# A change to a kernel

A Trainium2 kernel in Tile. Each change is traced through the code before it is run; then its result is given, and at the end why.

## The inputs

From the reference program:

~~~python
D_MODEL = 1024
BATCH = 1
SEQ = 512
DEPTH = 4
N_MIXERS = 3
CHUNK = 64
NORM_EPS = 1e-6
RET_HEADS = 4
RET_QK_DIM = D_MODEL // RET_HEADS
RET_V_DIM = 2 * D_MODEL // RET_HEADS
RET_IN = 2 * RET_HEADS * RET_QK_DIM + 2 * RET_HEADS * RET_V_DIM
ROPE_BASE = 10000.0
CONV_WIDTH = 31
GLA_HEADS = 4
GLA_K_DIM = D_MODEL // 2 // GLA_HEADS
GLA_V_DIM = D_MODEL // GLA_HEADS
GLA_IN = 2 * GLA_HEADS * GLA_K_DIM + 2 * GLA_HEADS * GLA_V_DIM
GLA_GATE_RANK = 16
GLA_GATE_NORMALIZER = 16.0
D_FF = 4 * D_MODEL
N_RET = (DEPTH + 2) // 3
N_CONV = (DEPTH + 1) // 3
N_GLA = DEPTH // 3
F32 = jnp.float32
kernel_name = "hybrid_retention_conformer_gla_encoder"
~~~

The reference program's inputs, by name, type and shape:

~~~text
x: float32 [1, 512, 1024]
positions: int32 [1, 512]
norm_gains: float32 [4, 4, 1024]
ret_w_in: float32 [2, 1024, 6144]
ret_decay_logit: float32 [2, 2, 4]
ret_w_out: float32 [2, 2048, 1024]
conv_w_in: float32 [1, 1024, 2048]
conv_b_in: float32 [1, 2048]
conv_w_dw: float32 [1, 31, 1024]
conv_b_dw: float32 [1, 1024]
conv_ln_gain: float32 [1, 1024]
conv_ln_bias: float32 [1, 1024]
conv_w_out: float32 [1, 1024, 1024]
conv_b_out: float32 [1, 1024]
gla_w_in: float32 [1, 1024, 3072]
gla_gate_w1: float32 [1, 2, 1024, 16]
gla_gate_w2: float32 [1, 2, 16, 512]
gla_gate_b: float32 [1, 2, 512]
gla_norm_gain: float32 [1, 256]
gla_w_out: float32 [1, 1024, 1024]
mlp_w_up: float32 [4, 1024, 4096]
mlp_w_down: float32 [4, 4096, 1024]
~~~

## The kernel

This version passes the check below. Parts that the changes do not touch are left out, as marked.

~~~python
from contextlib import ExitStack
import numpy as np
import concourse.bass as bass
import concourse.tile as tile
from concourse import mybir
from concourse._compat import with_exitstack
F32 = mybir.dt.float32
F32R = mybir.dt.float32r
I32 = mybir.dt.int32
U8 = mybir.dt.uint8
AF = mybir.ActivationFunctionType
# ... lines 12 to 17 stand in the diff
D = 1024
KD = D // P
DEPTH = 4
EPS = 1e-6
HEADS = 4
CW = 31
PAD = CW // 2
TP = T + 2 * PAD
HALVES = ((0, T // 2), (T // 2, T))
# ... lines 27 to 33 left out
_cols("gain", DEPTH * 4 * KD)
# ... lines 35 to 40 left out
_cols("gla_gate_b", 2 * HEADS)
_cols("gla_norm_gain", 2)
_cols("decay", 2 * 2 * HEADS)
_cols("inv_freq", 1)
INV_2PI = "0.15915494309189533576888376337251436203445964574046"
def _pieces(n):
    from fractions import Fraction
    rest = Fraction(INV_2PI)
    out = []
    for _ in range(n):
        e = 0
        while rest * Fraction(2) ** e < 2048:
            e += 1
        top = int(rest * Fraction(2) ** e)
        out.append(float(Fraction(top) / Fraction(2) ** e))
        rest -= Fraction(top) / Fraction(2) ** e
    return out
TURN = _pieces(5)
MAGIC = 12582912.0
# ... lines 60 to 73 stand in the diff
        K = self.K
        nc = K.nc
        i = self.loaded
# ... lines 77 to 87 stand in the diff
        while len(self.ready) < 1 + ahead and self.loaded < self.n:
# ... lines 89 to 106 stand in the diff
        self.acc = K.rp.tile([P, T], F32, name="acc", tag="acc", bufs=2)
        self.seen = {}
    def add(self, src, c, square=True, scale=1.0):
        K = self.K
        nc = K.nc
        a, b = c
        first = [h for h in HALVES if a <= h[0] and h[1] <= b and not self.seen.get(h)]
        if square:
            if first:
                nc.scalar.activation(self.acc[:, a:b], src, AF.Square, scale=scale)
            else:
                t = K.tmp()
                nc.scalar.activation(t[:, a:b], src, AF.Square, scale=scale)
                nc.vector.tensor_tensor(self.acc[:, a:b], self.acc[:, a:b], t[:, a:b], ALU.add)
        else:
            if first:
                nc.scalar.activation(self.acc[:, a:b], src, AF.Copy)
            else:
                nc.vector.tensor_tensor(self.acc[:, a:b], self.acc[:, a:b], src, ALU.add)
# ... lines 126 to 128 left out
    def mean(self, c):
        K = self.K
        a, b = c
        ps = K.st()
        K.nc.tensor.matmul(ps[:, a:b], lhsT=self.ones, rhs=self.acc[:, a:b], start=True, stop=True)
        return ps
class Close:
    def __init__(self, K, layer, which, nxt):
        self.K, self.layer, self.which, self.nxt = K, layer, which, nxt
# ... lines 138 to 143 left out
    def first(self, n, ps):
        self.K.nc.scalar.activation(self.y(n), ps, AF.Copy)
    def add(self, n, ps, c=(0, T)):
# ... lines 147 to 153 left out
    def half(self, c):
        K, nc = self.K, self.K.nc
        a, b = c
        if self.r is None:
            self.r = K.rp.tile([P, T], F32, name="ro", tag="ro", bufs=1)
            if self.nxt is not None:
                K.X = K.new_x()
        K.rsqrt(self.r, self.sum.mean(c), c)
        ts = {}
        with K.tc.manual_schedule(engines={DVE}):
            for k in range(KD + 2):
                if k < KD:
                    ts[k] = K.tmp()
                    nc.vector.scalar_tensor_tensor(ts[k][:, a:b], self.ys[k][:, a:b], K.gain(self.layer, self.which, k), self.r[:, a:b], ALU.mult, ALU.mult)
                if 1 <= k <= KD:
                    hk = K.h[k - 1][:, a:b]
                    nc.vector.tensor_tensor(hk, hk, ts[k - 1][:, a:b], ALU.add)
                    if self.nxt is None:
                        nc.sync.dma_start(K.out[(k - 1) * P:k * P, a:b], hk)
                    else:
                        K.split_hi(K.X[k - 1], hk, c, K.gain(*self.nxt, k - 1))
                if k >= 2 and self.nxt is not None:
                    K.split_lo(K.X[k - 2], K.h[k - 2][:, a:b], c, K.gain(*self.nxt, k - 2))
class Kern:
    def __init__(self, ctx, tc, xT, pos, cst, wst, out):
# ... lines 179 to 181 left out
        self.wbufs = 6
        pool = lambda n, **k: ctx.enter_context(tc.tile_pool(name=n, bufs=1, **k))
        self.cp = pool("cp")
        self.wp = pool("wp")
        self.hp = pool("hp")
        self.tp = pool("tp")
        self.rp = pool("rp")
        self.pp = pool("pp", space=PSUM)
# ... lines 190 to 201 stand in the diff
        def const(name, v, w=P):
            t = self.cp.tile([P, w], F32, name=name)
            nc.vector.memset(t, v)
            return t
        self.ones = {n: const(f"ones{n}", 1.0 / n) for n in (D, 512)}
        self.eps = const("eps", EPS, 1)
        self.onecol = const("onecol", 1.0 / P, 1)
    def after(self, us, fn):
        self.later.append([us, fn])
    def tick(self, us):
        for e in self.later:
            e[0] -= us
        while self.later and self.later[0][0] <= 0:
            self.later.pop(0)[1]()
    def flush(self):
        while self.later:
            self.later.pop(0)[1]()
    def col(self, name, i=0):
        c = _COLS[name] + i
        return self.cst[:, c:c + 1]
    def gain(self, layer, which, i):
        return self.col("gain", (layer * 4 + which) * KD + i)
    def tmp(self):
        return self.tp.tile([P, T], F32, name="tmp", tag="tmp", bufs=6)
    def ps(self):
        return self.pp.tile([P, T], F32, name="ps", tag="ps", bufs=7)
    def st(self):
        return self.pp.tile([P, T], F32, name="st", tag="st", bufs=1)
    def pair(self, pool, tag, bufs, w=T):
        hi = pool.tile([P, w], F32R, name=f"{tag}h", tag=tag, bufs=bufs)
        lo = pool.tile([P, w], F32R, name=f"{tag}l", tag=tag, bufs=bufs)
        return hi, lo
    def split_hi(self, pr, src, c=(0, T), scale=None):
        hi = pr[0][:, c[0]:c[1]]
        if scale is None:
            self.nc.scalar.activation(hi, src, AF.Copy)
        else:
            self.nc.scalar.activation(hi, src, AF.Identity, scale=scale)
    def split_lo(self, pr, src, c=(0, T), scale=None):
        hi, lo = pr[0][:, c[0]:c[1]].bitcast(F32), pr[1][:, c[0]:c[1]]
        if scale is None:
            self.nc.vector.tensor_tensor(lo, src, hi, ALU.subtract)
        else:
            self.nc.vector.scalar_tensor_tensor(lo, src, scale, hi, ALU.mult, ALU.subtract)
    def split(self, pr, src, c=(0, T), scale=None):
        self.split_hi(pr, src, c, scale)
        self.split_lo(pr, src, c, scale)
# ... lines 249 to 254 left out
    def rsqrt(self, out, ms, c=(0, T), seed=None):
        nc = self.nc
        a, b = c
        y = self.tmp()
        z = self.tmp()
        nc.scalar.activation(y[:, a:b], ms[:, a:b], AF.Abs_reciprocal_sqrt, bias=self.eps)
        nc.vector.scalar_tensor_tensor(z[:, a:b], ms[:, a:b], self.eps, y[:, a:b], ALU.add, ALU.mult)
        nc.vector.scalar_tensor_tensor(z[:, a:b], z[:, a:b], -0.5, y[:, a:b], ALU.mult, ALU.mult)
        nc.vector.scalar_tensor_tensor(out[:, a:b], z[:, a:b], 1.5, y[:, a:b], ALU.add, ALU.mult)
    def cut(self, X, c):
        return X[0][:, c[0]:c[1]], X[1][:, c[0]:c[1]]
    def new_x(self):
        return [self.pair(self.hp, "x", 2 * KD) for _ in range(KD)]
# ... lines 268 to 274 stand in the diff
        s = Sums(self, self.ones[D])
        self.r = self.rp.tile([P, T], F32, name="rx", tag="rx", bufs=1)
        for k in range(KD):
            s.add(self.h[k], (0, T))
        def finish():
            self.rsqrt(self.r, s.mean((0, T)))
            then()
        self.after(us, finish)
    def lead(self, n, evac, then=None):
        pan = self.W.group(n)
        pss = [self.ps() for _ in range(n)]
        for c in HALVES:
            for k in range(KD):
                for i in range(n):
                    self.mm3(pss[i][:, c[0]:c[1]], pan[i].blk(k), self.cut(self.X[k], c), k == 0, k == KD - 1)
            self.flush()
        self.W.fill(self.wbufs - n)
        def rest():
            if then is not None:
                then()
            for i in range(n):
                evac(i, pss[i], (0, T))
        self.norm(1.5, rest)
    def proj(self, X=None, ks=KD):
        X = self.X if X is None else X
        p = self.W.next()
        ps = self.ps()
        for k in range(ks):
            self.mm3(ps, p.blk(k), X[k], k == 0, k == ks - 1)
        return ps
    def trail(self, tiles, evac, close):
        for c in HALVES:
            for blocks, X, n in tiles:
                ps = self.ps()
                for k in range(len(X)):
# ... lines 310 to 321 stand in the diff
                    lo, hi = c
                    t = self.tmp()
                    nc.vector.scalar_tensor_tensor(t[:, lo:hi], ps[:, lo:hi], 0.0, self.r[:, lo:hi], ALU.max, ALU.mult)
                    nc.scalar.activation(t[:, lo:hi], t[:, lo:hi], AF.Square)
                    self.split(act[n], t[:, lo:hi], c)
                n0 = 0
                if b == 0:
                    n0 = 4
                    self.lead(n0, up)
                for n in range(n0, KD):
                    up(n, self.proj(), (0, T))
                def down(n, ps, c):
                    if b == 0:
                        close.first(n, ps)
                    else:
                        close.add(n, ps, c)
                n1 = KD - 4 if b == FB - 1 else KD
                for n in range(n1):
                    down(n, self.proj(act), (0, T))
                    if b == FB - 1:
                        close.done(n)
                if n1 < KD:
                    pan = self.W.group(4, 4)
                    self.trail([([pan[i].blk(k) for k in range(KD)], act, n1 + i) for i in range(4)], down, close)
# ... lines 346 to 389 left out
    def retention(self, layer, j, close):
        nc = self.nc
        with self.tc.tile_pool(name="ret", bufs=1) as rp:
# ... lines 393 to 409 left out
            dist = rp.tile([P, EW], F32, name="dist")
            disti = rp.tile([P, EW], I32, name="disti", tag="E", bufs=1)
            nc.gpsimd.iota(disti, pattern=[[1, EW]], base=-384, channel_multiplier=-1)
            nc.gpsimd.tensor_copy(dist, disti)
            rcol = rp.tile([P, HEADS], F32, name="rcol")
            def tokens():
                st = self.st()
                for t in range(T // P):
                    nc.tensor.matmul(st[:, t:t + 1], lhsT=self.r[:, t * P:(t + 1) * P], rhs=self.onecol, start=True, stop=True)
                nc.vector.tensor_copy(rcol, st[:, :HEADS])
            def turn():
                if layer == 0:
                    self.angles(rp, "po", 8, cr, sr)
                nc.vector.tensor_tensor(cr, cr, self.r, ALU.mult)
                nc.vector.tensor_tensor(sr, sr, self.r, ALU.mult)
            def values(h):
                pan = self.W.group(4)
                v = []
                pss = [self.ps() for _ in range(4)]
                for half in ((0, 1), (2, 3)):
                    for k in range(KD):
                        wb = pan[k // 2].blk(k % 2, T)
                        for t in half:
                            self.mm3(pss[t], self.cut(self.X[k], (t * P, (t + 1) * P)), wb, k == 0, k == KD - 1)
                    if h == 0:
                        self.flush()
                def rest():
                    for t in range(4):
                        v.append(self.pair(rp, "v", 8))
# ... lines 439 to 445 stand in the diff
            def rotated():
                out = []
                for _ in range(2):
                    pa, pb = self.proj(), self.proj()
                    for p1, p2, op in ((pa, pb, ALU.subtract), (pb, pa, ALU.add)):
                        t1, t2 = self.tmp(), self.tmp()
# ... lines 452 to 454 left out
                        o = self.pair(rp, "qk", 8)
                        self.split(o, t1)
                        out.append(o)
                return out[:2], out[2:]
            def gates():
                g = []
                for f in range(4):
                    ps = self.proj()
                    g.append(rp.tile([P, T], F32, name="o", tag="o", bufs=4))
                    nc.vector.tensor_tensor(g[f], ps, self.r, ALU.mult)
                    nc.scalar.activation(g[f], g[f], AF.Silu)
                return g
            def gated(o):
                og = []
                for f in range(4):
                    ps = self.proj()
                    t = self.tmp()
                    nc.vector.tensor_tensor(t, ps, self.r, ALU.mult)
                    nc.scalar.activation(t, t, AF.Silu)
                    nc.vector.tensor_tensor(o[f], o[f], t, ALU.mult)
                    og.append(self.pair(rp, "po", 8))
                    self.split(og[f], o[f])
                return og
            def decay(h):
                E = rp.tile([P, EW], F32, name="E", tag="E", bufs=1)
# ... lines 480 to 483 left out
            def scores(q, k, E):
                ps4 = []
                for s in range(4):
                    ps = self.ps()
                    for i in range(2):
                        self.mm3(ps, self.cut(k[i], (s * P, (s + 1) * P)), q[i], i == 0, i == 1)
                    ps4.append(ps)
                pr = []
                for s in range(4):
                    t = self.tmp()
                    o = 384 - s * P
                    nc.vector.scalar_tensor_tensor(t, ps4[s], 1.0 / 16.0, E[:, o:o + T], ALU.mult, ALU.mult)
                    p = self.pair(rp, "po", 8)
                    self.split(p, t)
                    pr.append(p)
                return pr
            def attend(v, pr, g=None):
# ... lines 501 to 506 left out
                for f in range(4):
                    s2.add(pss[f], (0, T))
                    if g is None:
                        o.append(rp.tile([P, T], F32, name="o", tag="o", bufs=4))
                        nc.scalar.activation(o[f], pss[f], AF.Copy)
                    else:
                        o.append(g[f])
                        nc.vector.tensor_tensor(o[f], pss[f], g[f], ALU.mult)
                og = []
                def finish():
                    ro = self.rp.tile([P, T], F32, name="ro", tag="ro", bufs=1)
                    self.rsqrt(ro, s2.mean((0, T)))
                    for f in range(4):
                        nc.vector.tensor_tensor(o[f], o[f], ro, ALU.mult)
                        if g is not None:
                            og.append(self.pair(rp, "po", 8))
                            self.split(og[f], o[f])
                self.after(3.0, finish)
                return o if g is None else og
            def project(h, og):
                for m in range(4):
                    p = self.W.next()
                    for i in range(2):
                        ps = self.ps()
                        for k in range(4):
                            self.mm3(ps, p.blk(4 * i + k), og[k], k == 0, k == 3)
                        if h == 0:
                            close.first(2 * m + i, ps)
# ... lines 535 to 540 stand in the diff
                q, k = rotated()
                if h == 0:
                    g = gates()
                else:
# ... lines 545 to 557 stand in the diff
                msum = Sums(self, self.ones[D])
                ident = cp.tile([P, P], F32, name="ident")
                nc.gpsimd.memset(ident, 1.0)
                nc.gpsimd.affine_select(ident, ident, pattern=[[-1, P]], compare_op=ALU.is_equal, fill=0.0, base=0, channel_multiplier=1)
                def inp(n, ps, c):
                    i, gate = n // 2, n % 2 == 0
                    lo, hi = c
                    t = self.tmp()
                    nc.vector.tensor_tensor(t[:, lo:hi], ps[:, lo:hi], self.r[:, lo:hi], ALU.mult)
                    if gate:
                        if i not in sg:
                            sg[i] = cp.tile([P, T], F32, name="sg", tag="sg", bufs=2)
                        nc.scalar.activation(sg[i][:, lo:hi], t[:, lo:hi], AF.Sigmoid, bias=self.col("conv_b_in", KD + i))
                    else:
# ... lines 572 to 575 left out
                        nc.vector.scalar_tensor_tensor(hc[i][:, PAD + lo:PAD + hi], t[:, lo:hi], self.col("conv_b_in", i), sg[i][:, lo:hi], ALU.add, ALU.mult)
                whi = cp.tile([P, KD * CW], F32R, name="wdh")
                wlo = cp.tile([P, KD * CW], F32, name="wdl")
                wall = self.cst[:, _COLS["conv_w_dw"]:_COLS["conv_w_dw"] + KD * CW]
                nc.vector.tensor_copy(whi, wall)
                nc.vector.tensor_tensor(wlo, wall, whi.bitcast(F32), ALU.subtract)
# ... lines 582 to 590 left out
                def diag_taps(i):
                    npe, _ = self.taps[i]
# ... lines 593 to 605 left out
                        o = co[i] if n == 0 else cp.tile([P, T], F32, name="pr", tag="pr", bufs=3)
# ... lines 607 to 666 left out
            with self.tc.tile_pool(name="outp", bufs=1) as zp:
# ... lines 668 to 670 left out
                for c in HALVES:
                    lo, hi = c
                    mean = msum.mean(c)
                    nc.scalar.activation(mu[:, lo:hi], mean[:, lo:hi], AF.Copy)
                    nc.scalar.activation(var[:, lo:hi], mean[:, lo:hi], AF.Square)
                    sq = vsum.mean(c)
                    nc.vector.tensor_tensor(var[:, lo:hi], sq[:, lo:hi], var[:, lo:hi], ALU.subtract)
                    self.rsqrt(rs, var, c)
                    for i in range(KD):
                        z = co[i][:, lo:hi]
                        nc.vector.tensor_tensor(z, z, mu[:, lo:hi], ALU.subtract)
                        nc.vector.tensor_tensor(z, z, rs[:, lo:hi], ALU.mult)
                        nc.scalar.activation(z, z, AF.Silu, scale=self.col("conv_ln_gain", i), bias=self.col("conv_ln_bias", i))
                        self.split(Z[i], z, c)
                def outp(n, ps, c):
                    lo, hi = c
                    nc.vector.tensor_scalar(close.y(n)[:, lo:hi], ps[:, lo:hi], self.col("conv_b_out", n), None, ALU.add)
                pan = self.W.group(4)
                pss = [self.ps() for _ in range(4)]
                for c in HALVES:
                    for k in range(KD):
                        for i in range(4):
                            self.mm3(pss[i][:, c[0]:c[1]], pan[i].blk(k), self.cut(Z[k], c), k == 0, k == KD - 1)
                for i in range(4):
                    outp(i, pss[i], (0, T))
                    close.done(i)
                pan = self.W.group(4, 4)
                self.trail([([pan[i].blk(k) for k in range(KD)], Z, 4 + i) for i in range(4)], outp, close)
    def gla(self, layer, close):
        nc = self.nc
# ... lines 701 to 707 stand in the diff
            nc.gpsimd.iota(diff, pattern=[[-1, P]], base=0, channel_multiplier=1)
            later = gp.tile([P, P], U8, name="later")
            nc.gpsimd.tensor_scalar(later, diff, 0, None, ALU.is_gt)
            rcol = gp.tile([P, NB], F32, name="rcol")
            def tokens():
                st = self.st()
                for t in range(NB):
                    nc.tensor.matmul(st[:, t:t + 1], lhsT=self.r[:, t * P:(t + 1) * P], rhs=self.onecol, start=True, stop=True)
                nc.vector.tensor_copy(rcol, st[:, :NB])
            u1 = self.pair(gp, "og", 8)
            q, k = [None] * HEADS, [None] * HEADS
            def plain(dst, ps, c, scale, tag, bufs):
                lo, hi = c
                if dst[0][dst[1]] is None:
                    dst[0][dst[1]] = gp.tile([P, T], F32, name=tag, tag=tag, bufs=bufs)
                t = dst[0][dst[1]]
                if scale is None:
                    nc.vector.tensor_tensor(t[:, lo:hi], ps[:, lo:hi], self.r[:, lo:hi], ALU.mult)
                else:
                    nc.vector.scalar_tensor_tensor(t[:, lo:hi], ps[:, lo:hi], scale, self.r[:, lo:hi], ALU.mult, ALU.mult)
                return t
            SC = float(P) ** -0.5
            def first(i, ps, c):
                if i == 0:
                    t = self.tmp()
                    nc.vector.tensor_tensor(t[:, c[0]:c[1]], ps[:, c[0]:c[1]], self.r[:, c[0]:c[1]], ALU.mult)
                    self.split(u1, t[:, c[0]:c[1]], c)
                elif i == 1:
                    plain((q, 0), ps, c, SC, "q", 1)
# ... lines 737 to 761 stand in the diff
                out = {}
                for d in range(2):
                    c, tot = cum[h, d]
                    D = gp.tile([P, NB + 1], F32, name="D", tag="D", bufs=2)
                    nc.scalar.activation(D[:, :NB], tot, AF.Exp, scale=G16)
                    nc.vector.tensor_tensor(D[:, NB:], D[:, 1:2], D[:, 2:3], ALU.mult)
                    mid = gp.tile([P, NB], F32, name="mid", tag="mid", bufs=2)
                    nc.vector.tensor_copy(mid, c[:, P // 2 - 1::P])
                    df = self.tmp()
                    nc.vector.tensor_tensor(blocks(df), blocks(c), mid.unsqueeze(2).to_broadcast([P, NB, P]), ALU.subtract)
                    e1, e2 = self.tmp(), self.tmp()
                    sgn = 1.0 if d == 0 else -1.0
                    nc.scalar.activation(e1, df, AF.Exp, scale=sgn * G16)
                    nc.scalar.activation(e2, df, AF.Exp, scale=-sgn * G16)
                    qd = gp.tile([P, T], F32, name="qd", tag="qd", bufs=2)
                    kd = gp.tile([P, T], F32, name="kd", tag="kd", bufs=2)
                    nc.vector.tensor_tensor(qd, q[h], e1, ALU.mult)
                    nc.vector.tensor_tensor(kd, k[h], e2, ALU.mult)
                    far, near = self.tmp(), self.tmp()
                    nc.vector.tensor_tensor(blocks(far[:, :3 * P]), tot[:, :3].unsqueeze(2).to_broadcast([P, 3, P]), blocks(c[:, :3 * P]), ALU.subtract)
                    nc.scalar.activation(far[:, :3 * P], far[:, :3 * P], AF.Exp, scale=G16)
                    nc.scalar.activation(near[:, :3 * P], c[:, P:], AF.Exp, scale=G16)
                    ks = gp.tile([P, 3 * P], F32, name="ks", tag="ks", bufs=2)
                    qs = gp.tile([P, 6 * P], F32, name="qs", tag="qs", bufs=2)
                    mul = lambda o, a, b: nc.vector.tensor_tensor(o, a, b, ALU.mult)
                    scl = lambda lo, i: nc.vector.tensor_scalar(qs[:, lo * P:(lo + 1) * P], qs[:, lo * P:(lo + 1) * P], D[:, i:i + 1], None, ALU.mult)
                    if d == 0:
                        mul(ks, k[h][:, :3 * P], far[:, :3 * P])
                        mul(qs[:, :3 * P], q[h][:, P:], near[:, :3 * P])
# ... lines 791 to 801 left out
            def scores(dec):
                mm = nc.tensor.matmul
                (qdf, kdf, qsf, ksf), (qdb, kdb, qsb, ksb) = dec[0], dec[1]
                blk = lambda t, i: t[:, i * P:(i + 1) * P]
                pd = self.ps()
                for s in range(NB):
                    mm(blk(pd, s), lhsT=blk(kdb, s), rhs=blk(qdb, s), start=True, stop=True)
                pr = []
                for s in range(NB):
                    ps = self.ps()
                    mm(blk(ps, s), lhsT=blk(kdf, s), rhs=blk(qdf, s), start=True, stop=True)
                    if s < 3:
                        a, n = ((0, 3), (3, 2), (5, 1))[s]
                        mm(ps[:, (s + 1) * P:], lhsT=blk(ksf, s), rhs=qsf[:, a * P:(a + n) * P], start=True, stop=True)
                    if s > 0:
                        a, n = ((5, 1), (3, 2), (0, 3))[s - 1]
                        mm(ps[:, :s * P], lhsT=blk(ksb, s - 1), rhs=qsb[:, a * P:(a + n) * P], start=True, stop=True)
                    t = self.tmp()
                    nc.scalar.activation(t, ps, AF.Copy)
                    nc.vector.copy_predicated(blk(t, s), later, blk(pd, s))
                    p = self.pair(gp, "p", 4)
                    self.split(p, t)
                    pr.append(p)
                return pr
            def values():
                pan = self.W.group(2)
                v = []
                for half in ((0, 1), (2, 3)):
                    pss = {t: self.ps() for t in half}
                    for kk in range(KD):
                        wb = pan[kk // 4].blk(kk % 4, 2 * P)
                        for t in half:
                            self.mm3(pss[t][:, :2 * P], self.cut(self.X[kk], (t * P, (t + 1) * P)), wb, kk == 0, kk == KD - 1)
                    for t in half:
                        o = self.pair(gp, "v", 8, 2 * P)
                        self.split(o, pss[t][:, :2 * P], (0, 2 * P), rcol[:, t:t + 1])
                        v.append(o)
                return v
            def attend(v, pr, g=None):
# ... lines 841 to 846 left out
                for f in range(2):
                    s2.add(pss[f], (0, T), scale=2.0)
                    if g is None:
                        o.append(gp.tile([P, T], F32, name="o", tag="o", bufs=2))
# ... lines 851 to 863 left out
                self.after(3.0, finish)
                return o if g is None else og
            def gates():
                g = []
                for f in range(2):
                    ps = self.proj()
                    g.append(gp.tile([P, T], F32, name="o", tag="o", bufs=2))
                    nc.vector.tensor_tensor(g[f], ps, self.r, ALU.mult)
                    nc.scalar.activation(g[f], g[f], AF.Silu)
                return g
            def gated(o):
                og = []
                for f in range(2):
                    ps = self.proj()
                    t = self.tmp()
                    nc.vector.tensor_tensor(t, ps, self.r, ALU.mult)
                    nc.scalar.activation(t, t, AF.Silu)
                    nc.vector.tensor_tensor(o[f], o[f], t, ALU.mult)
                    og.append(self.pair(gp, "og", 8))
                    self.split(og[f], o[f])
                return og
            def project(h, og):
                for m in range(2):
                    p = self.W.next()
                    for i in range(4):
                        ps = self.ps()
                        for kk in range(2):
                            self.mm3(ps, p.blk(2 * i + kk), og[kk], kk == 0, kk == 1)
                        if h == 0:
# ... lines 893 to 919 stand in the diff
                tiles.append((b, ogs[-2] + ogs[-1], n))
# ... lines 921 to 927 stand in the diff
            close = self.close(layer, 1, (layer, 2))
            if kind == 0:
                self.retention(layer, j, close)
            elif kind == 1:
                self.conv(layer, close)
            else:
                self.gla(layer, close)
            self.mlp(self.close(layer, 3, (layer + 1, 0) if layer + 1 < DEPTH else None))
        self.flush()
@with_exitstack
def kernel_body(ctx: ExitStack, tc: tile.TileContext, xT: bass.AP, pos: bass.AP, cst: bass.AP, wst: bass.AP, out: bass.AP):
    Kern(ctx, tc, xT, pos, cst, wst, out).run()
def _feat(W, n):
    return W[:, n * P:(n + 1) * P].reshape(KD, P, P).transpose(1, 0, 2).reshape(P, 8 * P)
def _retention_panels(w_in, w_out):
    qk, vd = D, 2 * D
    def values(h):
        c = 2 * qk + h * T
        return [w_in[2 * i * P:2 * (i + 1) * P, c:c + T].reshape(2, P, T).transpose(1, 0, 2).reshape(P, 8 * P) for i in range(4)]
    def heads(h):
        return [_feat(w_in[:, o:o + qk], 2 * h + i) for o in (0, qk) for i in range(2)]
    def gates(h, fs):
        return [_feat(w_in[:, 2 * qk + vd:], 4 * h + f) for f in fs]
    def outs(h, ms):
        r = w_out[h * T:(h + 1) * T]
        return [r[:, 2 * m * P:2 * (m + 1) * P].reshape(4, P, 2, P).transpose(1, 2, 0, 3).reshape(P, 8 * P) for m in ms]
    out = []
    for h in range(HEADS):
        out += values(h) + heads(h)
        if h > 0:
            out += outs(h - 1, range(4))
        out += gates(h, range(4))
    return out + outs(HEADS - 1, range(4))
# ... lines 961 to 965 left out
def _gla_panels(w_in, w1, w2, w_out):
# ... lines 967 to 974 left out
    k = lambda h: _feat(w_in[:, kd:], h)
    g = lambda i: _feat(w_in[:, 2 * kd + vd:], i)
    def values(h):
        c = 2 * kd + 2 * P * h
        return [w_in[4 * i * P:4 * (i + 1) * P, c:c + 2 * P].reshape(4, P, 2 * P).transpose(1, 0, 2).reshape(P, 8 * P) for i in range(2)]
    def outs(h):
# ... lines 981 to 992 stand in the diff
    for b in range(4):
        out += [_feat(w_up, KD * b + n) for n in range(KD)]
        out += [_feat(w_down[b * D:(b + 1) * D], n) for n in range(KD)]
    return out
def _per_feature(a):
    return a.reshape(-1, P).T
def kernel(**inputs):
# ... lines 1000 to 1003 left out
    xT = np.ascontiguousarray(a["x"][0].T)
    pos = np.ascontiguousarray(np.broadcast_to(a["positions"][0], (P, T)))
    half = P
    inv = (np.float64(10000.0) ** (-np.arange(half, dtype=np.float64) / half)).astype(f32)
    parts = [
# ... lines 1009 to 1015 left out
        _per_feature(a["gla_gate_b"][0]),
        _per_feature(a["gla_norm_gain"][0]),
        np.broadcast_to(a["ret_decay_logit"].reshape(1, -1), (P, 2 * 2 * HEADS)),
        inv.reshape(P, 1),
    ]
    cst = np.ascontiguousarray(np.concatenate(parts, axis=1))
# ... lines 1022 to 1035 left out
    for name, arr in (("xT", xT), ("pos", pos), ("cst", cst), ("wst", wst)):
        arrays[f"in_{name}_dram"] = arr
        args.append(nc.dram_tensor(f"in_{name}_dram", arr.shape, mybir.dt.from_np(arr.dtype), kind="ExternalInput").ap())
    args.append(nc.dram_tensor("out_0_dram", (D, T), F32, kind="ExternalOutput").ap())
# ... lines 1040 to 1043 left out
~~~

## The check

Each version is built for the chip and then run in the instruction-level simulator with its race detector on. The run must end, and the outputs must be finite and agree with the reference within bounds. A version can fail by a data race, a semaphore race, a deadlock, NaN or inf, wrong values, a read of memory that it has not written, or a refusal by the build. The simulator fills memory that was never written with NaN and refuses most reads of bytes that still belong to an earlier tile. Tile gives a tile its slot at its first write; tiles of one tag take their slots in the order in which the code first writes them, while other ready work may be reordered; a deadlock over slots is found when the kernel is built.

## Change 1, to the kernel above

~~~diff
--- before.py
+++ after.py
@@ -12,6 +12,7 @@
 ALU = mybir.AluOpType
 PSUM = bass.MemoryType.PSUM
 PE = mybir.EngineType.PE
+ACT = mybir.EngineType.Activation
 DVE = mybir.EngineType.DVE
 P = 128
 T = 512
@@ -60,14 +61,19 @@
 class Panel:
     def __init__(self, hi, lo):
         self.hi, self.lo = hi, lo
+        self.w = 8 * P // len(hi)
     def blk(self, i, w=P):
-        return self.hi[:, i * w:(i + 1) * w], self.lo[:, i * w:(i + 1) * w]
+        t, a = divmod(i * w, self.w)
+        return self.hi[t][:, a:a + w], self.lo[t][:, a:a + w]
 class Stream:
     def __init__(self, K, src, ahead):
         self.K, self.src, self.ahead = K, src, ahead
         self.n = src.shape[0]
         self.ready, self.loaded, self.at = [], 0, 0
         self.aside = {}
+    def ring(self):
+        K = self.K
+        return [[K.wp.tile([P, 8 * P], F32R, name=n, tag=n, bufs=K.wbufs)] for n in ("whi", "wlo")]
     def prep(self):
         if self.loaded >= self.n:
             return
@@ -77,11 +83,12 @@
         self.loaded += 1
         raw = K.wp.tile([P, 8 * P], F32, name="wraw", tag="wraw", bufs=3)
         nc.sync.dma_start(raw, self.src[i])
-        pool, bufs = self.aside.pop(i, (K.wp, K.wbufs))
-        hi = pool.tile([P, 8 * P], F32R, name="whi", tag="whi", bufs=bufs)
-        lo = pool.tile([P, 8 * P], F32R, name="wlo", tag="wlo", bufs=bufs)
-        nc.scalar.activation(hi, raw, AF.Copy)
-        nc.vector.tensor_tensor(lo, raw, hi.bitcast(F32), ALU.subtract)
+        hi, lo = self.aside.pop(i, self.ring)()
+        w = 8 * P // len(hi)
+        for j in range(len(hi)):
+            r = raw[:, j * w:(j + 1) * w]
+            nc.scalar.activation(hi[j], r, AF.Copy)
+            nc.vector.tensor_tensor(lo[j], r, hi[j].bitcast(F32), ALU.subtract)
         self.ready.append(Panel(hi, lo))
     def next(self, ahead=None):
         ahead = self.ahead if ahead is None else ahead
@@ -89,18 +96,21 @@
             self.prep()
         self.at += 1
         return self.ready.pop(0)
-    def keep(self, pool, first, n):
-        for i in range(n):
-            self.aside[self.at + first + i] = (pool, n)
+    def keep(self, first, allocs):
+        for i, fn in enumerate(allocs):
+            self.aside[self.at + first + i] = fn
     def fill(self, n):
         while len(self.ready) < n and self.loaded < self.n:
             self.prep()
     def group(self, n, ahead=0):
-        while len(self.ready) < n + ahead and self.loaded < self.n:
-            self.prep()
+        self.fill(n + ahead)
         self.at += n
         out, self.ready = self.ready[:n], self.ready[n:]
         return out
+def _spare(pool, tag, bufs, w=8 * P):
+    def alloc():
+        return [[pool.tile([P, w], F32R, name=f"w{tag}", tag=tag, bufs=bufs) for _ in range(8 * P // w)] for _ in range(2)]
+    return alloc
 class Sums:
     def __init__(self, K, ones):
         self.K, self.ones = K, ones
@@ -190,12 +200,10 @@
         self.dram_cos = tc.dram_tile([P, T], F32, name="dram_cos")
         self.dram_sin = tc.dram_tile([P, T], F32, name="dram_sin")
         self.cst = self.cp.tile([P, _NCOL], F32, name="cst")
-        nc.scalar.dma_start(self.cst, cst)
-        self.h = []
-        for k in range(KD):
-            t = self.hp.tile([P, T], F32, name="h", tag="h", bufs=KD)
-            (nc.sync if k % 2 == 0 else nc.scalar).dma_start(t, xT[k * P:(k + 1) * P, :])
-            self.h.append(t)
+        g = DEPTH * 4 * KD
+        nc.scalar.dma_start(self.cst[:, :g], cst[:, :g])
+        nc.gpsimd.dma_start(self.cst[:, g:], cst[:, g:])
+        self.h, self.xT = [], xT
         self.pos = pos
         self.W = Stream(self, wst, 3)
         self.later = []
@@ -268,7 +276,12 @@
     def first_norm(self):
         self.X = self.new_x()
         for k in range(KD):
-            self.split(self.X[k], self.h[k], scale=self.gain(0, 0, k))
+            t = self.hp.tile([P, T], F32, name="h", tag="h", bufs=KD)
+            self.nc.scalar.dma_start(t, self.xT[k * P:(k + 1) * P, :])
+            self.h.append(t)
+            self.split(self.X[k], t, scale=self.gain(0, 0, k))
+            if k % 2 == 0:
+                self.W.prep()
     def close(self, layer, which, nxt):
         return Close(self, layer, which, nxt)
     def norm(self, us, then):
@@ -310,12 +323,12 @@
                     self.mm3(ps[:, c[0]:c[1]], blocks[k], self.cut(X[k], c), k == 0, k == len(X) - 1)
                 evac(n, ps, c)
                 close.done(n, c)
-            self.after(3.0, lambda c=c: close.half(c))
+            self.after(3.0 if c[0] == 0 else 5.0, lambda c=c: close.half(c))
     def mlp(self, close):
         nc = self.nc
         FB = 4
         with self.tc.tile_pool(name="mlp", bufs=1) as mp:
-            self.W.keep(mp, FB * 2 * KD - 4, 4)
+            self.W.keep(FB * 2 * KD - 4, [_spare(mp, "w", 8)] * 4)
             for b in range(FB):
                 act = [self.pair(mp, "act", 2 * KD) for _ in range(KD)]
                 def up(n, ps, c):
@@ -439,7 +452,7 @@
                         self.split(v[t], pss[t], scale=rcol[:, t:t + 1])
                 if h == 0:
                     self.W.fill(self.wbufs - 4)
-                    self.norm(1.5, lambda: (tokens(), rest(), turn()))
+                    self.norm(6.0, lambda: (tokens(), rest(), turn()))
                 else:
                     rest()
                 return v
@@ -535,6 +548,7 @@
                         else:
                             close.add(2 * m + i, ps)
             og = None
+            self.W.keep(60, [_spare(rp, t, 8, T) for t in ("qk", "qk", "v", "v")])
             for h in range(HEADS):
                 v = values(h)
                 E = decay(h)
@@ -545,13 +559,13 @@
                     project(h - 1, og)
                 pr = scores(q, k, E)
                 og = attend(v, pr, g) if h == 0 else gated(attend(v, pr))
-            pan = self.W.group(4, 2)
+            pan = self.W.group(4, 4)
             tiles = [([pan[n // 2].blk(4 * (n % 2) + k) for k in range(4)], og, n) for n in range(KD)]
             self.trail(tiles, close.add, close)
     def conv(self, layer, close):
         nc = self.nc
         with self.tc.tile_pool(name="conv", bufs=1) as op:
-            self.W.keep(op, 3 * KD - 4, 4)
+            self.W.keep(3 * KD - 4, [_spare(op, "w", 8)] * 4)
             with self.tc.tile_pool(name="taps", bufs=1) as cp:
                 hc, sg = {}, {}
                 co = [None] * KD
@@ -701,7 +715,7 @@
         NB = T // P
         G16 = 1.0 / 16.0
         with self.tc.tile_pool(name="gla", bufs=1) as gp:
-            reset = gp.tile([P, 6 * P], F32, name="reset", tag="qs", bufs=2)[:, :T]
+            reset = gp.tile([P, T], F32, name="reset")
             nc.gpsimd.memset(reset, 1.0)
             nc.gpsimd.memset(reset.rearrange("p (b t) -> p b t", t=P)[:, :, 0:1], 0.0)
             diff = gp.tile([P, P], I32, name="diff", tag="qd", bufs=2)
@@ -737,25 +751,29 @@
                 elif i == 2:
                     plain((k, 0), ps, c, None, "k", 1)
             cum = {}
-            def log_gates(p, hs):
-                for h in hs:
+            def logits():
+                p = self.W.next()
+                for h in range(HEADS):
                     for d in range(2):
                         ps = self.ps()
                         self.mm3(ps, p.blk(d * HEADS + h), u1, True, True)
-                        b = self.col("gla_gate_b", d * HEADS + h)
-                        m, l = self.tmp(), self.tmp()
-                        nc.vector.tensor_scalar(m, ps, b, 0.0, ALU.add, ALU.min)
-                        nc.scalar.activation(l, ps, AF.Abs, bias=b)
-                        nc.scalar.activation(l, l, AF.Exp, scale=-1.0)
-                        nc.scalar.activation(l, l, AF.Ln, bias=1.0)
-                        nc.vector.tensor_tensor(m, m, l, ALU.subtract)
                         c = gp.tile([P, T], F32, name="c", tag="c", bufs=8)
-                        nc.vector.tensor_tensor_scan(c, reset, m, 0.0, ALU.mult, ALU.add)
-                        tot = gp.tile([P, NB], F32, name="tot", tag="tot", bufs=8)
-                        nc.vector.tensor_copy(tot, c[:, P - 1::P])
-                        if d == 1:
-                            nc.vector.tensor_tensor(c, c, m, ALU.subtract)
-                        cum[h, d] = (c, tot)
+                        nc.scalar.activation(c, ps, AF.Identity, bias=self.col("gla_gate_b", d * HEADS + h))
+                        cum[h, d] = c
+            def log_gates(h):
+                for d in range(2):
+                    c = cum[h, d]
+                    l = self.tmp()
+                    nc.scalar.activation(l, c, AF.Abs)
+                    nc.scalar.activation(l, l, AF.Exp, scale=-1.0)
+                    nc.scalar.activation(l, l, AF.Ln, bias=1.0)
+                    nc.vector.scalar_tensor_tensor(l, c, 0.0, l, ALU.min, ALU.subtract)
+                    nc.vector.tensor_tensor_scan(c, reset, l, 0.0, ALU.mult, ALU.add)
+                    tot = gp.tile([P, NB], F32, name="tot", tag="tot", bufs=4)
+                    nc.vector.tensor_copy(tot, c[:, P - 1::P])
+                    if d == 1:
+                        nc.vector.tensor_tensor(c, c, l, ALU.subtract)
+                    cum[h, d] = (c, tot)
             def blocks(t):
                 return t.rearrange("p (b t) -> p b t", t=P)
             def decays(h):
@@ -893,27 +911,36 @@
                             close.first(4 * m + i, ps)
                         else:
                             close.add(4 * m + i, ps)
+            def following(h):
+                plain((q, h + 1), self.proj(), (0, T), SC, "q", 1)
+                plain((k, h + 1), self.proj(), (0, T), None, "k", 1)
             ogs = []
-            self.lead(3, first, tokens)
-            for h in range(HEADS):
-                if h == 0:
-                    v = values()
-                    wg = self.W.next()
-                    log_gates(wg, (0,))
-                else:
-                    plain((q, h), self.proj(), (0, T), SC, "q", 1)
-                    plain((k, h), self.proj(), (0, T), None, "k", 1)
-                dec = decays(h)
-                if 0 < h < HEADS - 1:
-                    project(h - 1, ogs[h - 1])
-                if h > 0:
-                    v = values()
-                else:
-                    g = gates()
-                    log_gates(wg, range(1, HEADS))
-                pr = scores(dec)
-                ogs.append(attend(v, pr, g) if h == 0 else gated(attend(v, pr)))
-            pan = self.W.group(4, 2)
+            self.W.keep(30, [_spare(gp, "c", 8, T), _spare(gp, "c", 8, T)])
+            with self.tc.manual_schedule(engines={ACT}):
+                self.lead(3, first, tokens)
+                v = values()
+                logits()
+                nc.scalar.preload_act_table_set("natural_log_exp_and_others")
+                log_gates(0)
+                dec = decays(0)
+                g = gates()
+                for h in range(HEADS):
+                    if h > 0:
+                        v = values()
+                    if 0 < h < HEADS - 1:
+                        project(h - 1, ogs[h - 1])
+                    if h == 0:
+                        following(h)
+                    pr = scores(dec)
+                    o = attend(v, pr, g if h == 0 else None)
+                    if h > 0 and h + 1 < HEADS:
+                        following(h)
+                    if h + 1 < HEADS:
+                        nc.scalar.preload_act_table_set("natural_log_exp_and_others")
+                        log_gates(h + 1)
+                        dec = decays(h + 1)
+                    ogs.append(o if h == 0 else gated(o))
+            pan = self.W.group(4, 4)
             tiles = []
             for n in range(KD):
                 b = [pan[2 * i + n // 4].blk(2 * (n % 4) + kk) for i in range(2) for kk in range(2)]
@@ -921,7 +948,7 @@
             self.trail(tiles, close.add, close)
     def run(self):
         self.taps = [(0, 10)] * 2 + [(8, 10)] * 2 + [(12, 10)] * 2 + [(20, 0)] * 2
-        self.shift_at = 30.0
+        self.shift_at = 36.0
         self.first_norm()
         for layer in range(DEPTH):
             kind, j = layer % 3, layer // 3
@@ -981,12 +1008,13 @@
         r = w_out[2 * P * h:2 * P * (h + 1)]
         return [r[:, 4 * m * P:4 * (m + 1) * P].reshape(2, P, 4, P).transpose(1, 2, 0, 3).reshape(P, 8 * P) for m in range(2)]
     out = [_feat(w1p, 0), q(0), k(0)] + values(0) + [w2p.reshape(P, 8 * P)]
-    for h in range(HEADS):
-        if h > 0:
-            out += [q(h), k(h)]
-        if 0 < h < HEADS - 1:
-            out += outs(h - 1)
-        out += (values(h) if h > 0 else []) + [g(2 * h), g(2 * h + 1)]
+    gates = lambda h: [g(2 * h), g(2 * h + 1)]
+    out += gates(0) + [q(1), k(1)]
+    for h in range(1, HEADS):
+        out += values(h)
+        if h < HEADS - 1:
+            out += outs(h - 1) + [q(h + 1), k(h + 1)]
+        out += gates(h)
     return out + outs(HEADS - 2) + outs(HEADS - 1)
 def _mlp_panels(w_up, w_down):
     out = []
~~~

### Trace

1. Hunks in order, no judgement. `ACT` constant. `Panel` takes lists of tiles and `blk` uses divmod. `Stream.ring` and `prep` take allocators, tags whi/wlo, `wbufs` 6. `keep` stores functions; `group` uses `fill`; `_spare` is new. The `cst` load is split over two queues. The `h` loads move to `first_norm`, with four early `prep` calls. Trail delay is 5.0 for the second half. `mlp` and `conv` spares use tag "w", 8 bufs. Retention norm delay is 6.0, panels 60-63 go into tags qk and v, and `group(4, 4)`. In gla: own `reset` tile, `logits`/`log_gates` split, new head order, manual ACT order, panels 30-31 in tag c. `shift_at` is 36. Host gla panel order changes.

2. Panel indexing. Ring: len(hi)=1, w=1024, `divmod(i*128,1024)` gives t=0, the old slice. Spare T: len 2, w=512; blk(0) is tile 0 at 0, blk(3) tile 0 at 384, blk(4) tile 1 at 0, blk(7) tile 1 at 384. `r = raw[:, j * w:(j + 1) * w]` fills both tiles. No block straddles; `blk(k % 2, T)` is used only on ring panels.

3. Ring allocator: `self.aside.pop(i, self.ring)()` returns `[[whi],[wlo]]`, which unpacks into hi and lo. The spare returns two lists. `[_spare(mp, "w", 8)] * 4` shares one closure, but each call makes new tiles: 4 panels × 2 = 8 tiles in 8 slots, the same bytes as 4+4 before.

4. `first_norm`. The gain columns read by `split` come from the `cst` DMAs; the tile dependency tracks both, wherever the gain offset lies. `self.h.append(t)` precedes any later `self.h[k]`. The `prep` calls at k=0,2,4,6 load panels 0-3, and `self.W` exists from the constructor. `values(0)` calls group(4) and pops these four.

5. Retention keep: panels per head are 12, 16, 16, 16, so outs(3) are 60-63, as `keep(60, ...)` says. When is 60 first written? Head 3: values 44-47, heads 48-51, outs 52-55, gates 56-59. `next` for 57 loads 60, in `gated` f=1, after the code for `scores` (last q,k) and the attend call (last v). Panels 60 and 61 take 8 qk slots, 62 and 63 take 8 v slots; each tag has 8. The earlier tiles' readers come earlier in the code, so the slots free. Ring order is 56,57,58,59,64,65,66,67; 66 waits for 56, whose matmuls are already issued. The trail sits inside the `with`, so pool rp outlives the panels.

6. Norm 6.0 in retention: could `rotated` read `cr`/`sr`, or `attend` read `v`, before `turn` and `rest` are issued? The tick inside `mm3` is in left-out lines. If it charges about three 512-column matmuls, each `mm3` is near 0.64 us, a proj about 5.1 and pa plus pb about 10.2. The callback then fires in pb, before the DVE ops. PSUM then: 4 pss + pa + pb = 6 of 7 slots, `st` apart. The deferred mean matmul falls inside pb's accumulation group, but in another bank, so PSUM flags stay apart; the Trainium skill makes the first-matmul clear act per bank and quadrant. It holds, subject to the hidden charge.

7. Trail 5.0: half 1 falls due in the next lead, in retention's `values(0)` before layer 3, or at the flush in `run` after the last mlp. gla's first pass has 24 `mm3` of 256 columns, about 7.7 us, and `self.flush()` after it forces the call before the second half of X is read. `K.X = K.new_x()` was done by half 0, within the trail's second pass. Closed by flush.

8. gla panel order. Host: 0-2 u,q0,k0; 3-4 values; 5 w2; 6-7 gates; 8-9 q1,k1; head 1: 10-11 values, 12-13 outs0, 14-15 q2,k2, 16-17 gates; head 2: 18-25 alike; head 3: 26-27 values, 28-29 gates; 30-33 outs 2 and 3. Kernel: lead 3, values 2, logits 1, gates 2, following(0) 2; h=1 values, project(0), following(1), gated; h=2 alike; h=3 values, gated. Every trip matches, and 34 panels agree with keep(30) plus 4.

9. Tag c. Eight c tiles are written in `logits`; spares 30 and 31 need 4 tiles each, 8 in all. Ahead is 3: next(25) ends with 28 loaded, next(28) loads 30 and 31, in gated(3). The last reader of c is decays(3), at the end of trip h=2, earlier in code. The slots free.

10. Gate arithmetic. c = logit + bias; l becomes ln(1+exp(-|c|)); then `(c min 0) - l`, the log-sigmoid. The scan writes c from reset and l, neither being c. For d=1, c - l equals the old c - m. `tot` with 4 slots: head h+1 uses two while head h's are already read by decays(h). The scan needs `reset`, which no longer shares a qs slot: 2 KiB more, the total not formable here.

11. q and k with one slot: following(0) writes q1 after decays(0) read q0; following(h) runs before decays(h+1) and after decays(h). Good. dec tiles (bufs 2): decays(h+1) follows scores(h) in code. v: values(h+1) follows attend(h).

12. Is `og` filled when used? `finish` for h=0 is due after 3.0; log_gates(1) and decays(1) issue no ticking matmuls, but values(1) has 32 `mm3` of 256 columns, so the lists fill before project(0). For h=1,2 following(h) ticks past 3.0 before `gated` touches o. For h=3 the first proj in `gated` does so. og has 8 slots, 4 pairs: u1, og0 (2), og1 (2, the last on u1's slots after logits), og2 after project(0), og3 after project(1).

13. Deadlock with ACT in code order. `scores` makes 8 p tiles in 4 slots: `split_hi` for s=2 waits for attend's read of pr[0]. That PE work needs pss: pd + 4 ps + 2 pss = 7 slots, and v, whose ACT work is earlier. It needs no later ACT instruction, provided attend's left-out loop takes s outermost. Ring prep on ACT: next(5) loads 6,7,8 on slots of 0,1,2, whose matmuls are already issued. tmp: `decays` takes five per d, each released by earlier-coded readers.

14. Nesting: the lead's flush or tick runs `close.half`, which opens `manual_schedule(engines={DVE})` inside the ACT one. Whether the builder accepts that is not shown. Likewise `preload_act_table_set` and the conv use of `shift_at` lie in unseen code. Wrong functions are not implied by the preload: loads are still placed before activations that need them, as the Trainium skill says of the compiler back end.

15. Weighing: no printed line gives a fault. The riskiest new access is the reuse of the c slots by panels 30 and 31; it is closed by `next` reaching them only in gated(3), after `dec = decays(h + 1)` of h=2. What remains is a build refusal from nesting or space, or a slot deadlock under the ACT order. A pass is the forecast.

Verdict before the run: it passes the check (chance of passing: 77 in 100).

### Result

The version passed the check.

## Why change 1 passed

A near version deadlocked:

~~~text
DeadlockException: Deadlock detected!
Tile q_11741 (needed by I-11742, InstTensorScalarPtr from kernel.py::741) is waiting for a slot of tag 'q' (without tag= or offset=, a tile's tag is its name) of pool 'gla' (bufs=1); all of that tag's slots are held by q_11397.
Tile qs_11634 (needed by I-11636, InstTensorTensor from kernel.py::804) is waiting for a slot of tag 'qs' (without tag= or offset=, a tile's tag is its name) of pool 'gla' (bufs=2); all of that tag's slots are held by qs_11605, reset_11116.
[cut]
~~~

From that version to this one:

~~~diff
--- before.py
+++ after.py
@@ -716,5 +716,5 @@
         G16 = 1.0 / 16.0
         with self.tc.tile_pool(name="gla", bufs=1) as gp:
-            reset = gp.tile([P, 6 * P], F32, name="reset", tag="qs", bufs=2)[:, :T]
+            reset = gp.tile([P, T], F32, name="reset")
             nc.gpsimd.memset(reset, 1.0)
             nc.gpsimd.memset(reset.rearrange("p (b t) -> p b t", t=P)[:, :, 0:1], 0.0)
~~~

The riskiest place is the lifetime of `reset` against the two `qs` slots. `tensor_tensor_scan(c, reset, l, ...)` reads it for every head, and `log_gates(3)` now comes after `decays(2)`. `decays` needs one `qs` tile for each d, and both live until `scores`, so nothing else may hold one of the two slots for long. The line that keeps this right is `reset = gp.tile([P, T], F32, name="reset")`, a slot of its own.

The near version differs in that line only. Its message names `qs_11634` waiting while `qs_11605` and `reset_11116` hold the slots, and a `q` tile waiting behind `q_11397`. Likely the waiting tile is the d=1 tile of `decays(0)`, and `q_11741` is the next head's q from `following(0)`. `reset` is freed only by the last scan, whose `l` is a `tmp` tile. Tiles of one tag are first written in code order, so that `l` comes after the `t` tiles of `scores(0)`, and those for `s > 0` need the waiting `qs` tile.

Before the change the same sharing held: `log_gates(wg, range(1, HEADS))` stood before `scores` in the code and needed no later `decays`, with 8 `c` and 8 `tot` slots, so those scans could run and free `reset`.

The deciding rule is that a slot returns only after its tile's last reader; the message bears it out by naming the holders. The near version gave no program, so nothing reached a chip.

The trace in hindsight. Step 10 came closest: it says `reset` "no longer shares a qs slot", but treats this as 2 KiB of space and not as the removal of a cycle. Step 11 checks the two-slot `decays` tiles across heads without asking who else uses `qs`, and step 15 ranks the `c` slots as riskiest, so the protecting line was passed over.

The pass settles, for the build and simulator, step 14's nested `manual_schedule`, step 10's space, and step 13's ACT order. Steps 6, 13 and 14 rested on left-out lines: the tick charge in `mm3`, the loop in `attend`, the conv use of `shift_at`.

To carry over. When a change moves a constant's last read past other tiles that need the slots of its tag, recount that tag with the constant counted as held until that last read.
